# A change to a kernel

A Trainium2 kernel in Tile. Each change is traced through the code before it is run; then its result is given, and at the end why.

## The inputs

From the reference program:

~~~python
D_MODEL = 1024
BATCH = 1
SEQ = 2048
DEPTH = 2
CHUNK = 64
PLE_DIM = 256
N_A = DEPTH // 2
N_B = DEPTH - N_A
POOL_WINDOWS = (2, 4, 8, 16)
N_POOL_GROUPS = len(POOL_WINDOWS)
POOL_GROUP_DIM = D_MODEL // N_POOL_GROUPS
POOL_WMAX = max(POOL_WINDOWS)
SB_HEADS = 16
SB_HEAD_DIM = D_MODEL // SB_HEADS
SB_SCALE = SB_HEAD_DIM ** -0.5
Q_BLOCK = 128
EPS = 1e-6
kernel_name = "yoco_pool_stickbreaking_hybrid"
_drawn_inputs = setup_inputs
def setup_inputs(seed: int = 0) -> dict:
    key = jax.random.key(seed)
    ks = jax.random.split(key, 20)
    D, C = D_MODEL, POOL_GROUP_DIM
    f32 = jnp.float32
    def nrm(k, shape, fan_in, gain=1.0):
        return jax.random.normal(k, shape, f32) * (gain * fan_in ** -0.5)
    def gain(k, shape):
        return 1.0 + 0.05 * jax.random.normal(k, shape, f32)
    return {
        "x": jax.random.normal(ks[0], (BATCH, SEQ, D), f32),
        "p": jax.random.normal(ks[1], (DEPTH, BATCH, SEQ, PLE_DIM), f32),
        "a_norm": gain(ks[2], (N_A, D)),
        "a_w_in": nrm(ks[3], (N_A, D, 2 * D), D),
        "a_w_group": nrm(ks[4], (N_A, N_POOL_GROUPS, C, C), C),
        "a_scale": gain(ks[5], (N_A, D)),
        "a_w_out": nrm(ks[6], (N_A, D, D), D, 0.5),
        "kv_norm": gain(ks[7], (D,)),
        "w_kv": nrm(ks[8], (D, 2 * D), D),
        "k_norm": gain(ks[9], (SB_HEAD_DIM,)),
        "b_norm": gain(ks[10], (N_B, D)),
        "b_w_in": nrm(ks[11], (N_B, D, 2 * D), D),
        "b_q_norm": gain(ks[12], (N_B, SB_HEAD_DIM)),
        "b_w_out": nrm(ks[13], (N_B, D, D), D, 0.5),
        "ple_w": nrm(ks[14], (DEPTH, PLE_DIM, D), PLE_DIM, 0.5),
        "ple_gate_w": nrm(ks[15], (DEPTH, D, D), D),
    }
def setup_inputs(seed=0):
    import zlib
    import numpy as np
    out = dict(_drawn_inputs(seed))
    spreads = {}
    factors = {'a_norm': 3.169,
     'a_scale': 4.426,
     'kv_norm': 6.002,
     'k_norm': 8.0,
     'b_norm': 5.954,
     'b_q_norm': 8.0}
    for name, (base, spread) in spreads.items():
        noise = np.random.default_rng([zlib.crc32(name.encode()), seed]).standard_normal(out[name].shape)
        drawn = base * np.exp(spread * noise) if base else spread * noise
        out[name] = __import__('jax').numpy.asarray(drawn.astype(out[name].dtype))
    for name, factor in factors.items():
        out[name] = (out[name] * factor).astype(out[name].dtype)
    return out
~~~

## The kernel

This version passes the check below.

~~~python
from collections import deque
from contextlib import ExitStack
import concourse.bass as bass
import concourse.tile as tile
from concourse import mybir
from concourse._compat import with_exitstack
from concourse.masks import make_identity
F32 = mybir.dt.float32
F32R = mybir.dt.float32r
AF = mybir.ActivationFunctionType
ALU = mybir.AluOpType
AX = mybir.AxisListType
P = 128
D = 1024
S = 2048
KT = D // P
NH = 16
HD = 64
W5 = 512
WB = 256
NSUB = S // W5
EPS = 1e-6
WIN = (2, 4, 8, 16)
HALO = 16
UNITS = 9
LAG_T, LAG_G = 5, 7
def f(ap):
    return ap.bitcast(F32)
@with_exitstack
def trunk_kernel(ctx, tc, x, p, a_norm, wu_t, wz_a, w_group, a_scale, a_w_out, kv_norm, w_kv,
                 k_norm, b_norm, b_w_q, b_w_z, b_q_norm, b_w_out, ple_a, ple_b, gate_a, gate_b, out):
    nc = tc.nc
    V, A, G, T = nc.vector, nc.scalar, nc.gpsimd, nc.tensor
    cp = ctx.enter_context(tc.tile_pool(name="cp", bufs=1))
    dram = ctx.enter_context(tc.tile_pool(name="dram", bufs=1, space=bass.MemoryType.DRAM))
    ident = cp.tile([P, P], F32, name="ident")
    make_identity(nc, ident)
    ones = cp.tile([P, 1], F32, name="ones")
    V.memset(ones, 1.0)
    zeros = cp.tile([P, 1], F32, name="zeros")
    V.memset(zeros, 0.0)
    neghalf = cp.tile([P, 8], F32, name="neghalf")
    V.memset(neghalf, -0.5)
    rcnt = cp.tile([P, 4, HALO], F32, name="rcnt")
    for g, w in enumerate(WIN):
        V.memset(rcnt[:, g, :], 1.0 / w)
        for i in range(w - 1):
            V.memset(rcnt[:, g, i : i + 1], 1.0 / (i + 1))
    g_a = cp.tile([P, KT], F32, name="g_a")
    gains = cp.tile([P, 3 * KT], F32, name="gains")
    g_s, g_b, g_kv = (gains[:, i * KT : (i + 1) * KT] for i in range(3))
    gqk = cp.tile([P, 1], F32, name="gqk")
    gs = cp.tile([P, 2], F32, name="gs")
    halo = [[cp.tile([P, HALO], F32, name=f"halo{o}_{i}") for i in range(2)] for o in range(KT)]
    for o in range(KT):
        V.memset(halo[o][0], 0.0)
    def scratch(name, shape):
        return dram.tile(shape, F32, name=name)
    x2d = [[scratch(f"x2d{s}_{o}", [P, W5]) for o in range(KT)] for s in range(NSUB)]
    zd = [[scratch(f"zd{s}_{o}", [P, W5]) for o in range(KT)] for s in range(NSUB)]
    od = [[scratch(f"od{s}_{o}", [P, 2, W5]) for o in range(KT)] for s in range(NSUB)]
    qd = [[scratch(f"qd{s}_{m}", [P, 2, W5]) for m in range(NH // 2)] for s in range(NSUB)]
    kd = [[scratch(f"kd{s}_{m}", [P, 2, W5]) for m in range(NH // 2)] for s in range(NSUB)]
    vd = [[scratch(f"vd{s}_{b}", [8, P, 4, P]) for b in range(2)] for s in range(NSUB)]
    ve = [[scratch(f"ve{s}_{b}", [4, W5]) for b in range(2)] for s in range(NSUB)]
    pool = ctx.enter_context(tc.tile_pool(name="pool", bufs=2))
    psum = ctx.enter_context(tc.tile_pool(name="psum", bufs=2, space=bass.MemoryType.PSUM))
    def flat(tag, bufs, dt=F32):
        return lambda nm, dt=dt: pool.tile([P, W5], dt, tag=tag, name=nm, bufs=bufs)
    io = flat("io", 5)
    tmp_ = lambda nm: pool.tile([P, HALO + W5], F32, tag="tmp", name=nm, bufs=6)
    tmp = lambda nm: tmp_(nm)[:, 0:W5]
    row = flat("row", 6)
    keyt = flat("kk", 2, F32R)
    valt = flat("vv", 3, F32R)
    qryt = flat("q", 4, F32R)
    ppt = flat("pp", 9)
    pair = lambda nm: pool.tile([P, 2, W5], F32R, tag="act", name=nm, bufs=16)
    t4 = lambda nm: pool.tile([P, 2, W5], F32R, tag="t4", name=nm, bufs=3)
    att = lambda nm: pool.tile([P, 2, W5], F32R, tag="at", name=nm, bufs=3)
    state = {"solo": True, "turn": 0, "lo": 0}
    def bank(tag, nm):
        return psum.tile([P, W5], F32, tag=tag, name=nm)
    def dense():
        if not state["solo"]:
            return bank("psd", "psd")
        state["turn"] += 1
        return bank(("psd", "psl", "pso")[state["turn"] % 3], "psd")
    def turned():
        return bank("psa", "pst").rearrange("q (j t) -> q j t", j=4)
    def rsqrt_mean(out_ap, ss, n, tag):
        w = ss.shape[-1]
        ms = pool.tile([P, w], F32, tag=tag + "ms", name="ms")
        G.tensor_scalar(out=ms, in0=ss, scalar1=1.0 / n, scalar2=EPS, op0=ALU.mult, op1=ALU.add)
        G.tensor_tensor(out=out_ap, in0=ms, in1=neghalf[:, 0:w], op=ALU.pow)
    def split(pr, src, lo):
        A.copy(out=pr[:, 0], in_=src)
        lo.tensor_tensor(out=pr[:, 1], in0=src, in1=f(pr[:, 0]), op=ALU.subtract)
    once = {}
    plan = []
    wq = {"out": 0, "back": 0, "cap": 2, "by": nc.scalar}
    held = deque()
    def put_split(pr, raw, kts, gain):
        if gain is None:
            A.copy(out=pr[:, 0], in_=raw)
            state["lo"] += 1
            (G if state["lo"] % 3 else V).tensor_tensor(out=pr[:, 1], in0=raw, in1=f(pr[:, 0]), op=ALU.subtract)
            return
        for i, kt in enumerate(kts):
            g = gain[:, kt : kt + 1]
            A.activation(out=pr[:, 0, i], in_=raw[:, i], func=AF.Identity, scale=g)
            V.scalar_tensor_tensor(out=pr[:, 1, i], in0=raw[:, i], scalar=g, in1=f(pr[:, 0, i]),
                                   op0=ALU.mult, op1=ALU.subtract)
    def unit(key, src, kts, n, gain, keep):
        kk = len(kts)
        pr = pool.tile([P, 2, kk, n], F32R, tag="wpair", name="wpair", bufs=UNITS)
        if key in once:
            nc.sync.dma_start(out=f(pr), in_=once[key])
            return pr, kts
        raw = io("wraw").rearrange("q (k n) -> q k n", k=kk)
        wq["by"].dma_start(out=raw, in_=src[:, kts[0] : kts[-1] + 1])
        put_split(pr, raw, kts, gain)
        if keep:
            once[key] = scratch(f"once{len(once)}", [P, 2, kk, n])
            nc.sync.dma_start(out=once[key], in_=f(pr))
        return pr, kts
    def pump():
        while wq["out"] < len(plan) and wq["out"] - wq["back"] < wq["cap"]:
            key, src, kts, n, gain, keep = plan[wq["out"]]
            if src is None and key not in once:
                return
            held.append(unit(key, src, kts, n, gain, keep))
            wq["out"] += 1
    def take(n):
        pump()
        return [held.popleft() for _ in range(n)]
    def give_back():
        wq["back"] += 1
        pump()
    PAIRS = [(0, 1), (2, 3), (4, 5), (6, 7)]
    def plan_block(nm, src, b, gain=None, keep=False, order=PAIRS):
        for kts in order:
            plan.append(((nm, b, kts), None if src is None else src[b], kts, WB, gain, keep))
    def plan_wide(nm, src, b, gain):
        for kt in range(KT):
            plan.append(((nm, b, kt), src[b], (kt,), W5, gain, True))
    def plan_kvq(b):
        plan_wide("q", b_w_q, b, g_b)
        plan_wide("k", w_kv, b, g_kv)
        plan_wide("v", w_kv, 2 + b, g_kv)
    def plan_group(g):
        plan.append((("wg", g), w_group[g], (0, 1), WB, None, False))
    def plan_post():
        for b in range(4):
            plan_block("bo", b_w_out, b)
        for b in range(4):
            plan_block("bg", gate_b, b)
            plan_block("bl", ple_b, b, order=PAIRS[:1])
    for s in range(NSUB):
        if s == 0:
            plan_group(3)
            plan_group(2)
        for g in (3, 2, 1, 0):
            plan_block("za", wz_a, g, g_a, True)
            plan_block("wf", None, g)
            if s == 0 and g > 1:
                plan_group(g - 2)
        for b in range(4):
            plan_block("ao", a_w_out, b, order=PAIRS[::-1])
        for b in range(4):
            plan_block("ag", gate_a, b)
            plan_block("al", ple_a, b, order=PAIRS[:1])
        for b in range(4):
            plan_block("zb", b_w_z, b, g_b, True)
        plan_kvq(0)
        plan_kvq(1)
    for c in range(NSUB):
        plan_post()
    def product(ps, us, acts, c0, back):
        n = len(acts)
        i = 0
        for u, kts in us:
            for e, kt in enumerate(kts):
                hi, lo = (u[:, l, e, c0 : c0 + P] for l in range(2))
                T.matmul(ps, hi, acts[kt][:, 0], start=(i == 0), stop=False)
                yield
                T.matmul(ps, hi, acts[kt][:, 1], start=False, stop=False)
                yield
                i += 1
                T.matmul(ps, lo, acts[kt][:, 0], start=False, stop=(i == n))
                if back and e == len(kts) - 1:
                    give_back()
                yield
    def product2(pss, us, acts):
        n = sum(len(kts) for _, kts in us)
        i = [0, 0]
        for part, back in ((us[:-1], False), (us[-1:], True)):
            for k in range(2):
                for u, kts in part:
                    for e, kt in enumerate(kts):
                        hi, lo = (u[:, l, e, k * P : k * P + P] for l in range(2))
                        T.matmul(pss[k], hi, acts[kt][:, 0], start=(i[k] == 0), stop=False)
                        yield
                        T.matmul(pss[k], hi, acts[kt][:, 1], start=False, stop=False)
                        yield
                        i[k] += 1
                        T.matmul(pss[k], lo, acts[kt][:, 0], start=False, stop=(i[k] == n))
                        yield
        for _ in us:
            give_back()
    def fold(g):
        parts = {}
        raws = {}
        for h in range(2):
            for c in range(2):
                raws[c, h] = raw = io("uraw")
                nc.sync.dma_start(out=raw, in_=wu_t[2 * g + c, :, h * W5 : (h + 1) * W5])
        (wg, _), = take(1)
        for h in range(2):
            for c in range(2):
                raw = raws[c, h]
                hi, lo = ppt("uh", F32R), ppt("ul", F32R)
                A.copy(out=hi, in_=raw)
                V.tensor_tensor(out=lo, in0=raw, in1=f(hi), op=ALU.subtract)
                parts[c, h] = (hi, lo)
        for kts in PAIRS:
            ps = dense().rearrange("q (e n) -> q e n", e=2)
            for e, kt in enumerate(kts):
                ks = slice(kt % 4 * P, kt % 4 * P + P)
                for c in range(2):
                    for l, r in ((0, 0), (1, 0), (0, 1)):
                        T.matmul(ps[:, e], parts[c, kt // 4][l][:, ks], wg[:, r, c],
                                 start=(c == 0 and l == r), stop=(c == 1 and r == 1))
                        yield
            pr = att("wf").rearrange("q l (e n) -> q l e n", e=2)
            for e, kt in enumerate(kts):
                gn = g_a[:, kt : kt + 1]
                A.activation(out=pr[:, 0, e], in_=ps[:, e], func=AF.Identity, scale=gn)
                V.scalar_tensor_tensor(out=pr[:, 1, e], in0=ps[:, e], scalar=gn, in1=f(pr[:, 0, e]),
                                       op0=ALU.mult, op1=ALU.subtract)
            d = once["wf", g, kts] = scratch(f"wf{g}_{kts[0]}", [P, 2, 2, WB])
            nc.sync.dma_start(out=d, in_=f(pr))
        give_back()
    def bcast(r, nm):
        ps = turned()
        for j in range(4):
            T.transpose(ps[:, j, :], r[:, j : j + 1].to_broadcast([P, P]), ident)
        rb = pool.tile([P, W5], F32, tag="rb", name="rb" + nm, bufs=2)
        A.copy(out=rb, in_=ps.rearrange("q j t -> q (j t)"))
        return rb
    def token_norm(total, nm):
        ps = turned()
        for j in range(4):
            T.matmul(ps[:, 0, j : j + 1], total[:, j * P : (j + 1) * P], ones, start=True, stop=True)
        ss = pool.tile([P, 4], F32, tag="ss" + nm, name="ss")
        A.copy(out=ss, in_=ps[:, 0, 0:4])
        r = pool.tile([P, 4], F32, tag="r" + nm, name="r")
        rsqrt_mean(r, ss, D, nm)
        return r
    def gather_squares(ck, nm, o, src):
        if o == 0:
            ck[nm] = pool.tile([P, W5], F32, tag="acc", name="acc", bufs=1)
            A.activation(out=ck[nm], in_=src, func=AF.Square)
            return
        sq = tmp("sq")
        A.activation(out=sq, in_=src, func=AF.Square)
        G.tensor_tensor(out=ck[nm], in0=ck[nm], in1=sq, op=ALU.add)
    chunk = [{} for _ in range(NSUB)]
    first_x = []
    def load_first():
        for o in range(KT):
            xin = (qryt, ppt, keyt, valt)[(0, 2, 0, 3, 0, 2, 0, 3)[o]]("xin", F32)
            (nc.sync, nc.scalar)[o % 2].dma_start(out=xin, in_=x[o * P : (o + 1) * P, 0:W5])
            first_x.append(xin)
    def prep(s):
        ck = chunk[s]
        ck["x"] = []
        for o in range(KT):
            if s:
                xin = io("xin")
                nc.sync.dma_start(out=xin, in_=x[o * P : (o + 1) * P, s * W5 : (s + 1) * W5])
            else:
                xin = first_x[o]
            pr = pair("xp")
            split(pr, xin, G if s else V)
            ck["x"].append(pr)
            gather_squares(ck, "acc1", o, xin)
            yield
        r = token_norm(ck["acc1"], "x")
        yield
        ck["rb1"] = bcast(r, "x")
        yield
    def silu(ps, rb):
        zr, sg = tmp("zr"), tmp("sg")
        V.tensor_tensor(out=zr, in0=ps, in1=rb, op=ALU.mult)
        A.activation(out=sg, in_=zr, func=AF.Sigmoid)
        G.tensor_tensor(out=zr, in0=zr, in1=sg, op=ALU.mult)
        return zr
    def pooled(s, o, ps, zr):
        ck, g = chunk[s], o // 2
        win = WIN[g]
        ub, us = tmp_("ub"), tmp_("us")
        G.tensor_copy(out=ub[:, 0:HALO], in_=halo[o][s % 2])
        V.tensor_tensor(out=ub[:, HALO:], in0=ps, in1=ck["rb1"], op=ALU.mult)
        G.tensor_copy(out=halo[o][(s + 1) % 2], in_=ub[:, W5 : W5 + HALO])
        cur, lo, sh = ub, 0, 1
        while sh < win:
            lo += sh
            n = HALO + W5 - sh
            V.tensor_tensor(out=us[:, lo:][:, ::-1], in0=cur[:, lo:][:, ::-1], in1=cur[:, lo - sh : n][:, ::-1],
                            op=ALU.add)
            cur, sh = us, sh * 2
        if s == 0:
            t0 = pool.tile([P, HALO], F32, tag="t0", name="t0")
            V.tensor_tensor(out=t0, in0=us[:, HALO : 2 * HALO], in1=rcnt[:, g], op=ALU.mult)
        po = us[:, HALO:]
        V.scalar_tensor_tensor(out=po, in0=po, scalar=1.0 / win, in1=ub[:, HALO:], op0=ALU.mult, op1=ALU.subtract)
        if s == 0:
            V.tensor_tensor(out=po[:, 0:HALO], in0=t0, in1=ub[:, HALO : 2 * HALO], op=ALU.subtract)
        V.scalar_tensor_tensor(out=po, in0=po, scalar=g_s[:, o : o + 1], in1=zr, op0=ALU.mult, op1=ALU.mult)
        pr = pair("mp")
        split(pr, po, G)
        ck["m"][o] = pr
    def mixer(s):
        ck = chunk[s]
        ck["m"] = {}
        for g in (3, 2, 1, 0):
            us, zs = take(4), []
            for k in range(2):
                ps = dense()
                yield from product(ps, us, ck["x"], k * P, k)
                zs.append(silu(ps, ck["rb1"]))
            us = take(4)
            for k in range(2):
                ps = dense()
                yield from product(ps, us, ck["x"], k * P, k)
                pooled(s, 2 * g + k, ps, zs[k])
            if s == 0 and g > 1:
                yield from fold(g - 2)
    def out_steps(acts, residual):
        res = []
        for b in range(4):
            us = take(4)
            pss = [dense(), dense()] if b == 0 else []
            if pss:
                yield from product2(pss, us, acts)
            for k in range(2):
                xr = io("xr")
                nc.sync.dma_start(out=xr, in_=residual(2 * b + k))
                if pss:
                    ps = pss[k]
                else:
                    ps = dense()
                    yield from product(ps, us, acts, k * P, k)
                V.tensor_tensor(out=xr, in0=ps, in1=xr, op=ALU.add)
                pr = pair("x1")
                split(pr, xr, V if k else G)
                res.append(pr)
        return res
    def load_ple(l, c):
        ple = []
        for k in range(2):
            pin = io("pin")
            nc.sync.dma_start(out=pin, in_=p[l, k * P : (k + 1) * P, c * W5 : (c + 1) * W5])
            pr = pair("ple")
            split(pr, pin, V)
            ple.append(pr)
        return ple
    def gate_steps(x1, ple, put):
        for b in range(4):
            us, ul = take(4), take(1)
            pss = [dense(), dense()] if b == 0 else []
            if pss:
                yield from product2(pss, us, x1)
            for k in range(2):
                o = 2 * b + k
                xj = tmp("xj")
                G.tensor_tensor(out=xj, in0=f(x1[o][:, 0]), in1=f(x1[o][:, 1]), op=ALU.add)
                if pss:
                    ps = pss[k]
                else:
                    ps = dense()
                    yield from product(ps, us, x1, k * P, k)
                sg = tmp("sg")
                A.activation(out=sg, in_=ps, func=AF.Sigmoid)
                pl = dense()
                yield from product(pl, ul, ple, k * P, k)
                V.tensor_tensor(out=sg, in0=pl, in1=sg, op=ALU.mult)
                V.tensor_tensor(out=sg, in0=sg, in1=xj, op=ALU.add)
                put(o, sg)
    lag, late = [], []
    def settle():
        while late:
            late.pop(0)()
    def kvq(s, kind, b):
        ck = chunk[s]
        us = take(KT)
        for j in range(4):
            tk = slice(j * P, (j + 1) * P)
            ps = dense()
            for kt in range(KT):
                u = us[kt][0]
                for xh, wh in ((0, 0), (1, 0), (0, 1)):
                    T.matmul(ps, ck["x2"][kt][:, xh, tk], u[:, wh, 0], start=(kt == 0 and xh == wh),
                             stop=(kt == KT - 1 and wh == 1))
                    if j == 3 and wh:
                        give_back()
                    yield
                if lag and (j, kt) in ((1, 2), (1, 5), (2, 1), (2, 4)):
                    lag.pop(0)()
            rj = ck["r2"][:, j : j + 1]
            settle()
            (valued if kind == "v" else keyed)(s, kind, b, j, ps, rj)
    def valued(s, kind, b, j, ps, rj):
        vr = row("vr")
        A.activation(out=vr, in_=ps, func=AF.Identity, scale=rj)
        vs = tmp("vs")
        for lo, hi in ((0, 112), (112, P - 1)):
            nc.scalar.dma_start(out=vs[lo + 1 : hi + 1], in_=vr[lo:hi])
        if j:
            nc.scalar.dma_start(out=vs[0:1], in_=chunk[s]["vr"][P - 1 : P])
        elif s:
            nc.scalar.dma_start(out=vs[0:1], in_=ve[s - 1][b][3:4])
        else:
            V.memset(vs[0:1], 0.0)
        nc.scalar.dma_start(out=ve[s][b][j : j + 1], in_=vr[P - 1 : P])
        chunk[s]["vr"] = vr
        late.append(lambda: differences(s, b, j, vr, vs))
    def differences(s, b, j, vr, vs):
        G.tensor_tensor(out=vs, in0=vs, in1=vr, op=ALU.subtract)
        vs = vs.rearrange("q (h d) -> q h d", d=HD)
        vv = t4("vv").rearrange("q l (h d) -> q (l h d)", d=HD).rearrange("q (h l d) -> q h l d", l=2, d=HD)
        A.copy(out=vv[:, :, 0, :], in_=vs)
        V.tensor_tensor(out=vv[:, :, 1, :], in0=vs, in1=f(vv[:, :, 0, :]), op=ALU.subtract)
        nc.sync.dma_start(out=vd[s][b][:, :, j, :].rearrange("h q n -> q h n"), in_=f(vv).rearrange("q h e d -> q h (e d)"))
    def keyed(s, kind, b, j, ps, rj):
        qs = row("qs")
        q8 = qs.rearrange("q (h d) -> q h d", d=HD)
        A.activation(out=qs, in_=ps, func=AF.Identity, scale=rj)
        sq = tmp("sqq")
        A.activation(out=sq, in_=qs, func=AF.Square)
        ss = pool.tile([P, 8], F32, tag="ssq", name="ssq")
        V.tensor_reduce(out=ss, in_=sq.rearrange("q (h d) -> q h d", d=HD), op=ALU.add, axis=AX.X)
        rq = pool.tile([P, 8], F32, tag="rq", name="rq")
        rsqrt_mean(rq, ss, HD, "q")
        V.tensor_tensor(out=q8, in0=q8, in1=rq.unsqueeze(2).to_broadcast([P, 8, HD]), op=ALU.mult)
        rows = chunk[s].setdefault((kind, b), [])
        rows.append(qs)
        if j < 3:
            return
        def finish(m):
            pt = turned()
            for i in range(4):
                T.transpose(pt[:, i, :], rows[i][:, m * P : (m + 1) * P], ident)
            pt = pt.rearrange("q j t -> q (j t)")
            hl = t4("hl")
            if kind == "k":
                split(hl, pt, V)
            else:
                A.activation(out=hl[:, 0], in_=pt, func=AF.Identity, scale=gqk)
                V.scalar_tensor_tensor(out=hl[:, 1], in0=pt, scalar=gqk, in1=f(hl[:, 0]),
                                       op0=ALU.mult, op1=ALU.subtract)
            nc.sync.dma_start(out=(kd if kind == "k" else qd)[s][4 * b + m], in_=f(hl))
        for m in range(4):
            lag.append(lambda m=m: finish(m))
    def every(gen, n, side):
        i = 0
        for _ in gen:
            i += 1
            if i % n == 0:
                next(side, None)
            yield
    def put_x2(s):
        ck = chunk[s]
        ck["x2"] = []
        def put(o, t):
            nc.sync.dma_start(out=x2d[s][o], in_=t)
            pr = pair("x2")
            split(pr, t, V)
            ck["x2"].append(pr)
            gather_squares(ck, "acc2", o, t)
        return put
    def gate_z(s):
        ck = chunk[s]
        def put(o, zr):
            sg = tmp("sg")
            A.activation(out=sg, in_=zr, func=AF.Sigmoid)
            G.tensor_tensor(out=zr, in0=zr, in1=sg, op=ALU.mult)
            nc.sync.dma_start(out=zd[s][o], in_=zr)
        us = take(4)
        pss = [dense(), dense()]
        yield from product2(pss, us, ck["x2"])
        first = []
        for k in range(2):
            zr = row("zr")
            A.copy(out=zr, in_=pss[k])
            first.append(zr)
        ck["r2"] = token_norm(ck["acc2"], "y")
        for b in range(1, 4):
            us = take(4)
            for k in range(2):
                o = 2 * b + k
                ps = dense()
                for i, _ in enumerate(product(ps, us, ck["x2"], k * P, k)):
                    if o == 2 and i == 20:
                        ck["rb2"] = rb = bcast(ck["r2"], "y")
                        for e, zr in enumerate(first):
                            V.tensor_tensor(out=zr, in0=zr, in1=rb, op=ALU.mult)
                            put(e, zr)
                    yield
                zr = tmp("zr")
                V.tensor_tensor(out=zr, in0=ps, in1=ck["rb2"], op=ALU.mult)
                put(o, zr)
    marks = set()
    def first_part(s):
        ck = chunk[s]
        yield from mixer(s)
        x1 = yield from out_steps(ck["m"], lambda o: x[o * P : (o + 1) * P, s * W5 : (s + 1) * W5])
        ple = load_ple(0, s)
        yield from gate_steps(x1, ple, put_x2(s))
        ck["side"] = prep(s + 1) if s + 1 < NSUB else iter(())
        yield from every(gate_z(s), 48, ck["side"])
        for kind in "qkv":
            yield from every(kvq(s, kind, 0), 48, ck["side"])
        settle()
        marks.add((s, 0))
    def second_part(s):
        ck = chunk[s]
        for kind in "qkv":
            yield from every(kvq(s, kind, 1), 96, ck["side"])
        settle()
        for _ in ck["side"]:
            pass
        marks.add((s, 1))
    def post(c):
        og = []
        for h2 in range(KT):
            pr = last["pair"] if (c, h2) == (NSUB - 1, KT - 1) else None
            if pr is None:
                pr = pair("og")
                nc.sync.dma_start(out=f(pr), in_=od[c][h2])
            og.append(pr)
        x3 = yield from out_steps(og, lambda o: x2d[c][o])
        ple = load_ple(1, c)
        yield from gate_steps(x3, ple, lambda o, t: nc.sync.dma_start(
            out=out[o * P : (o + 1) * P, c * W5 : (c + 1) * W5], in_=t))
    def stream():
        yield from first_part(0)
        for c in range(NSUB):
            yield from second_part(c)
            if c < NSUB - 1:
                yield from first_part(c + 1)
        for c in range(NSUB - 1):
            yield from post(c)
    kept = []
    def keep(key, src, kts):
        raw = io("kraw").rearrange("q (k n) -> q k n", k=2)
        nc.sync.dma_start(out=raw, in_=src[:, kts[0] : kts[-1] + 1])
        pr = t4("kp").rearrange("q l (k n) -> q l k n", k=2)
        put_split(pr, raw, kts, None)
        d = scratch(f"once{len(once)}", [P, 2, 2, WB])
        nc.sync.dma_start(out=d, in_=f(pr))
        once[key] = d
    for b in range(4):
        for kts in PAIRS:
            kept.append((("bo", b, kts), b_w_out[b], kts))
            kept.append((("bg", b, kts), gate_b[b], kts))
        kept.append((("bl", b, PAIRS[0]), ple_b[b], PAIRS[0]))
    def load_q(c, h):
        qa, qb = qryt("qa"), qryt("qb")
        rows = qd[c][h // 2][h % 2 * HD : (h % 2 + 1) * HD]
        for l in range(2):
            nc.sync.dma_start(out=f(qa)[l * HD : (l + 1) * HD], in_=rows[:, l])
            nc.sync.dma_start(out=f(qb)[(1 - l) * HD : (2 - l) * HD], in_=rows[:, l])
        return qa, qb
    def load_k(kc, h):
        kk = keyt("kk")
        rows = kd[kc][h // 2][h % 2 * HD : (h % 2 + 1) * HD]
        for l in range(2):
            nc.sync.dma_start(out=f(kk)[l * HD : (l + 1) * HD], in_=rows[:, l])
        return kk
    def load_v(kc, h):
        vv = valt("vv").rearrange("q (k n) -> q k n", k=4)
        nc.sync.dma_start(out=f(vv), in_=vd[kc][h // 8][h % 8])
        return vv
    def load_ends(c, b):
        en = pool.tile([P, 4, 4], F32, tag="en", name="en")
        for j in range(4):
            nc.scalar.dma_start(out=en[:, :, j], in_=ve[c][b][j].rearrange("(m q) -> q m", q=P))
        return en
    last = {}
    ends = {}
    def front(st, j):
        w = (j + 1) * P if st["diag"] else W5
        r0 = W5 - w
        ps = bank("psl", "psl")
        qs = slice(j * P, (j + 1) * P)
        (qa, qb), kk = st["q"], st["k"]
        T.matmul(ps[:, :w], qa[:, qs], kk[:, :w], start=True, stop=False)
        T.matmul(ps[:, :w], qb[:, qs], kk[:, :w], start=False, stop=True)
        pp = ppt("pp")
        A.activation(out=pp[:, r0:], in_=ps[:, :w], func=AF.Sigmoid, scale=-1.0)
        if st["diag"]:
            G.affine_select(out=pp[:, W5 - P :], in_=pp[:, W5 - P :], pattern=[[-1, P]], compare_op=ALU.is_gt,
                            fill=1.0, base=0, channel_multiplier=1)
        V.tensor_tensor_scan(out=pp[:, r0:][:, ::-1], data0=pp[:, r0:][:, ::-1],
                             data1=zeros.to_broadcast([P, w]),
                             initial=1.0 if st["diag"] else st["carry"][j], op0=ALU.mult, op1=ALU.add)
        st["carry"][j] = pp[:, r0 : r0 + 1]
        st["a"].append((pp, r0))
    def turn(st, kt):
        j0 = kt if st["diag"] else 0
        pt = bank("psa", "psa")
        for j in range(j0, 4):
            pp, r0 = st["a"][j]
            T.transpose(pt[:, j * P : (j + 1) * P], pp[:, r0 + kt * P : r0 + (kt + 1) * P], ident)
        at = att("at")
        cs = slice(j0 * P, W5)
        A.copy(out=at[:, 0, cs], in_=pt[:, cs])
        V.tensor_tensor(out=at[:, 1, cs], in0=pt[:, cs], in1=f(at[:, 0, cs]), op=ALU.subtract)
        st["at"][kt] = at
    def gather(st, kt):
        cs = slice((kt if st["diag"] else 0) * P, W5)
        if st["diag"] and kt == 0:
            st["o"].append(bank("pso", "pso"))
        po, at, vv = st["o"][0], st["at"].pop(kt), st["v"]
        T.matmul(po[:, cs], vv[:, kt, :], at[:, 0, cs], start=(st["diag"] and kt == 0), stop=False)
        T.matmul(po[:, cs], vv[:, kt, :], at[:, 1, cs], start=False, stop=(st["last"] and kt == 3))
        if st["last"] and kt == 3:
            half, os, c, h2 = st["h"] % 2, st["os"], st["c"], st["h"] // 2
            mine, other = slice(half * HD, (half + 1) * HD), slice((1 - half) * HD, (2 - half) * HD)
            A.copy(out=os[mine], in_=po[other])
            V.tensor_tensor(out=os[mine], in0=po[mine], in1=os[mine], op=ALU.add)
            if half:
                gated(c, h2, os)
    def gated(c, h2, os):
        zt = io("zt")
        nc.sync.dma_start(out=zt, in_=zd[c][h2])
        for j in range(4):
            js = slice(j * P, (j + 1) * P)
            A.activation(out=os[:, js], in_=os[:, js], func=AF.Identity, bias=ends[c, h2 // 4][:, h2 % 4, j : j + 1])
        G.tensor_tensor(out=os, in0=os, in1=zt, op=ALU.mult)
        pr = t4("op")
        split(pr, os, G)
        if (c, h2) == (NSUB - 1, KT - 1):
            last["pair"] = pr
        else:
            nc.sync.dma_start(out=od[c][h2], in_=f(pr))
    slots = [(c, h, kc) for c in range(NSUB) for h in range(NH) for kc in range(c, -1, -1)]
    active, head = {}, {}
    run = stream()
    def until(mark):
        while mark not in marks:
            next(run)
    def begin(i):
        c, h, kc = slots[i]
        until((c, h // 8))
        if kc == c:
            if h % 8 == 0:
                ends[c, h // 8] = load_ends(c, h // 8)
            os = head["os"] if h % 2 else pool.tile([P, W5], F32, tag="os", name="os", bufs=2)
            head.clear()
            head.update(q=load_q(c, h), carry=[None] * 4, o=[], os=os)
        active[i] = dict(head, c=c, h=h, k=load_k(kc, h), diag=kc == c, last=kc == 0, a=[], at={})
    def begin_v(i):
        c, h, kc = slots[i]
        active[i]["v"] = load_v(kc, h)
    def rate(i):
        c = slots[min(i, len(slots) - 1)][0]
        return (66 * 24.0) / (64 * (c + 1) - (5 if c < NSUB - 1 else 0))
    nc.scalar.dma_start(out=g_a, in_=a_norm)
    start = fold(3)
    next(start)
    load_first()
    for dst, v in ((g_s, a_scale), (g_b, b_norm), (g_kv, kv_norm), (gs[:, 0:1], k_norm), (gs[:, 1:2], b_q_norm)):
        nc.scalar.dma_start(out=dst, in_=v)
    V.scalar_tensor_tensor(out=gqk, in0=gs[:, 1:2], scalar=HD ** -0.5, in1=gs[:, 0:1],
                           op0=ALU.mult, op1=ALU.mult)
    wq["by"] = nc.sync
    for _ in start:
        pass
    side = prep(0)
    for _ in range(4):
        next(side)
    wq["cap"] = UNITS
    second = fold(2)
    next(second)
    for _ in range(4):
        next(side)
    for _ in second:
        pass
    for _ in side:
        pass
    until((0, 0))
    state["solo"] = False
    begin(0)
    begin_v(0)
    for _ in range(24):
        next(run)
    owed = 0.0
    count = 0
    def fill(share):
        nonlocal owed, count
        owed += share
        while owed >= 1.0:
            next(run, None)
            owed -= 1.0
            count += 1
            if count % 36 == 0 and kept:
                keep(*kept.pop(0))
    for n in range(4 * len(slots) + LAG_G):
        i, j = divmod(n, 4)
        x_ = rate(i)
        i2, j2 = divmod(n - LAG_T, 4)
        if 0 <= i2 < len(slots):
            turn(active[i2], j2)
        if i < len(slots):
            if j == 0 and i + 1 < len(slots):
                begin(i + 1)
            if j == 3 and i + 1 < len(slots):
                begin_v(i + 1)
            front(active[i], j)
        fill(x_ / 2)
        i3, j3 = divmod(n - LAG_G, 4)
        if 0 <= i3 < len(slots):
            gather(active[i3], j3)
            if j3 == 3:
                active.pop(i3)
        fill(x_ / 2)
    for _ in run:
        pass
    state["solo"] = True
    for _ in post(NSUB - 1):
        pass
    assert not kept and wq["out"] == len(plan)
_OUTS = [((1024, 2048), 'float32')]
def _laid_out(inputs):
    import numpy as np
    def blocks(w, n):
        k, cols = w.shape
        return w.reshape(k // 128, 128, cols // n, n).transpose(2, 1, 0, 3)
    def column(v):
        return v.reshape(-1, 128).T
    a = {k: np.asarray(v) for k, v in inputs.items()}
    a_in, b_in = a["a_w_in"][0], a["b_w_in"][0]
    group = a["a_w_group"][0]
    return {
        "x": a["x"][0].T,
        "p": a["p"][:, 0].transpose(0, 2, 1),
        "a_norm": column(a["a_norm"][0]),
        "wu_t": a_in[:, :1024].T.reshape(8, 128, 1024),
        "wz_a": blocks(a_in[:, 1024:], 256),
        "a_w_group": np.concatenate([blocks(g, 256) for g in group]),
        "a_scale": column(a["a_scale"][0]),
        "a_w_out": blocks(a["a_w_out"][0], 256),
        "kv_norm": column(a["kv_norm"]),
        "w_kv": blocks(a["w_kv"], 512),
        "k_norm": column(np.tile(a["k_norm"], 2)),
        "b_norm": column(a["b_norm"][0]),
        "b_w_q": blocks(b_in[:, :1024], 512),
        "b_w_z": blocks(b_in[:, 1024:], 256),
        "b_q_norm": column(np.tile(a["b_q_norm"][0], 2)),
        "b_w_out": blocks(a["b_w_out"][0], 256),
        "ple_a": blocks(a["ple_w"][0], 256),
        "ple_b": blocks(a["ple_w"][1], 256),
        "gate_a": blocks(a["ple_gate_w"][0], 256),
        "gate_b": blocks(a["ple_gate_w"][1], 256),
    }
def kernel(**inputs):
    import numpy as _np
    import concourse.bacc as _bacc
    import concourse.tile as _tile
    from concourse import mybir as _mybir
    from concourse.bass_utils import run_bass_kernel_spmd as _run
    nc = _bacc.Bacc("TRN2", target_bir_lowering=False, num_devices=1)
    arrays, args = {}, []
    for name, a in _laid_out(inputs).items():
        a = _np.ascontiguousarray(a)
        arrays[f"in_{name}_dram"] = a
        args.append(nc.dram_tensor(f"in_{name}_dram", a.shape, _mybir.dt.from_np(a.dtype), kind="ExternalInput").ap())
    for i, (shape, dtype) in enumerate(_OUTS):
        dt = _mybir.dt.from_np(_np.dtype(dtype))
        args.append(nc.dram_tensor(f"out_{i}_dram", shape, dt, kind="ExternalOutput").ap())
    with _tile.TileContext(nc) as tc:
        trunk_kernel(tc, *args)
    r = _run(nc, [arrays], core_ids=[0])
    got = tuple(r.results[0][f"out_{i}_dram"] for i in range(len(_OUTS)))
    return _np.ascontiguousarray(got[0].T)[None]
~~~

## The check

Each version is built for the chip and then run in the instruction-level simulator with its race detector on. The run must end, and the outputs must be finite and agree with the reference within bounds. A version can fail by a data race, a semaphore race, a deadlock, NaN or inf, wrong values, a read of memory that it has not written, or a refusal by the build. The simulator fills memory that was never written with NaN and refuses most reads of bytes that still belong to an earlier tile. Tile gives a tile its slot at its first write; tiles of one tag take their slots in the order in which the code first writes them, while other ready work may be reordered; a deadlock over slots is found when the kernel is built.

## Change 1, to the kernel above

~~~diff
--- before.py
+++ after.py
@@ -37,8 +37,10 @@
     make_identity(nc, ident)
     ones = cp.tile([P, 1], F32, name="ones")
     V.memset(ones, 1.0)
-    zeros = cp.tile([P, 1], F32, name="zeros")
-    V.memset(zeros, 0.0)
+    floor = cp.tile([P, W5], F32, name="floor")
+    V.memset(floor, 0.0)
+    G.affine_select(out=floor[:, W5 - P :], in_=floor[:, W5 - P :], pattern=[[-1, P]], compare_op=ALU.is_gt,
+                    fill=1.0, base=0, channel_multiplier=1)
     neghalf = cp.tile([P, 8], F32, name="neghalf")
     V.memset(neghalf, -0.5)
     rcnt = cp.tile([P, 4, HALO], F32, name="rcnt")
@@ -67,7 +69,7 @@
     psum = ctx.enter_context(tc.tile_pool(name="psum", bufs=2, space=bass.MemoryType.PSUM))
     def flat(tag, bufs, dt=F32):
         return lambda nm, dt=dt: pool.tile([P, W5], dt, tag=tag, name=nm, bufs=bufs)
-    io = flat("io", 5)
+    io = flat("io", 4)
     tmp_ = lambda nm: pool.tile([P, HALO + W5], F32, tag="tmp", name=nm, bufs=6)
     tmp = lambda nm: tmp_(nm)[:, 0:W5]
     row = flat("row", 6)
@@ -98,7 +100,7 @@
         lo.tensor_tensor(out=pr[:, 1], in0=src, in1=f(pr[:, 0]), op=ALU.subtract)
     once = {}
     plan = []
-    wq = {"out": 0, "back": 0, "cap": 2, "by": nc.scalar}
+    wq = {"out": 0, "back": 0, "cap": 1, "by": nc.scalar}
     held = deque()
     def put_split(pr, raw, kts, gain):
         if gain is None:
@@ -157,22 +159,22 @@
             plan_block("bg", gate_b, b)
             plan_block("bl", ple_b, b, order=PAIRS[:1])
     for s in range(NSUB):
-        if s == 0:
-            plan_group(3)
-            plan_group(2)
         for g in (3, 2, 1, 0):
+            if s == 0:
+                plan_group(g)
             plan_block("za", wz_a, g, g_a, True)
             plan_block("wf", None, g)
-            if s == 0 and g > 1:
-                plan_group(g - 2)
         for b in range(4):
             plan_block("ao", a_w_out, b, order=PAIRS[::-1])
         for b in range(4):
             plan_block("ag", gate_a, b)
             plan_block("al", ple_a, b, order=PAIRS[:1])
+        if s + 1 == NSUB:
+            plan_kvq(0)
         for b in range(4):
             plan_block("zb", b_w_z, b, g_b, True)
-        plan_kvq(0)
+        if s + 1 < NSUB:
+            plan_kvq(0)
         plan_kvq(1)
     for c in range(NSUB):
         plan_post()
@@ -208,21 +210,23 @@
                         yield
         for _ in us:
             give_back()
-    def fold(g):
-        parts = {}
+    maps = {}
+    def fold_load(g):
+        maps[g] = parts = {}
         raws = {}
         for h in range(2):
             for c in range(2):
-                raws[c, h] = raw = io("uraw")
-                nc.sync.dma_start(out=raw, in_=wu_t[2 * g + c, :, h * W5 : (h + 1) * W5])
-        (wg, _), = take(1)
+                raws[c, h] = io("uraw")
+                nc.sync.dma_start(out=raws[c, h], in_=wu_t[2 * g + c, :, h * W5 : (h + 1) * W5])
         for h in range(2):
             for c in range(2):
-                raw = raws[c, h]
                 hi, lo = ppt("uh", F32R), ppt("ul", F32R)
-                A.copy(out=hi, in_=raw)
-                V.tensor_tensor(out=lo, in0=raw, in1=f(hi), op=ALU.subtract)
+                A.copy(out=hi, in_=raws[c, h])
+                V.tensor_tensor(out=lo, in0=raws[c, h], in1=f(hi), op=ALU.subtract)
                 parts[c, h] = (hi, lo)
+    def fold(g):
+        parts = maps.pop(g)
+        (wg, _), = take(1)
         for kts in PAIRS:
             ps = dense().rearrange("q (e n) -> q e n", e=2)
             for e, kt in enumerate(kts):
@@ -252,6 +256,8 @@
         ps = turned()
         for j in range(4):
             T.matmul(ps[:, 0, j : j + 1], total[:, j * P : (j + 1) * P], ones, start=True, stop=True)
+        return rooted(ps, nm)
+    def rooted(ps, nm):
         ss = pool.tile([P, 4], F32, tag="ss" + nm, name="ss")
         A.copy(out=ss, in_=ps[:, 0, 0:4])
         r = pool.tile([P, 4], F32, tag="r" + nm, name="r")
@@ -284,9 +290,19 @@
             pr = pair("xp")
             split(pr, xin, G if s else V)
             ck["x"].append(pr)
-            gather_squares(ck, "acc1", o, xin)
+            if s:
+                gather_squares(ck, "acc1", o, xin)
+            else:
+                sq = tmp("sq")
+                A.activation(out=sq, in_=xin, func=AF.Square)
+                if o == 0:
+                    sums = turned()
+                for j in range(4):
+                    tc.keep_in_program_order(
+                        T.matmul(sums[:, 0, j : j + 1], sq[:, j * P : (j + 1) * P], ones,
+                                 start=(o + j == 0), stop=(o == KT - 1 and j == 3)))
             yield
-        r = token_norm(ck["acc1"], "x")
+        r = token_norm(ck["acc1"], "x") if s else rooted(sums, "x")
         yield
         ck["rb1"] = bcast(r, "x")
         yield
@@ -325,18 +341,20 @@
         ck = chunk[s]
         ck["m"] = {}
         for g in (3, 2, 1, 0):
+            if s == 0 and g < 3:
+                yield from fold(g)
             us, zs = take(4), []
             for k in range(2):
                 ps = dense()
                 yield from product(ps, us, ck["x"], k * P, k)
                 zs.append(silu(ps, ck["rb1"]))
+            if s == 0 and g:
+                fold_load(g - 1)
             us = take(4)
             for k in range(2):
                 ps = dense()
                 yield from product(ps, us, ck["x"], k * P, k)
                 pooled(s, 2 * g + k, ps, zs[k])
-            if s == 0 and g > 1:
-                yield from fold(g - 2)
     def out_steps(acts, residual):
         res = []
         for b in range(4):
@@ -406,6 +424,8 @@
                     if j == 3 and wh:
                         give_back()
                     yield
+                if j == 0 and kt == 5 and "r2" not in ck:
+                    ck["r2"] = token_norm(ck["acc2"], "y")
                 if lag and (j, kt) in ((1, 2), (1, 5), (2, 1), (2, 4)):
                     lag.pop(0)()
             rj = ck["r2"][:, j : j + 1]
@@ -416,14 +436,14 @@
         A.activation(out=vr, in_=ps, func=AF.Identity, scale=rj)
         vs = tmp("vs")
         for lo, hi in ((0, 112), (112, P - 1)):
-            nc.scalar.dma_start(out=vs[lo + 1 : hi + 1], in_=vr[lo:hi])
+            nc.sync.dma_start(out=vs[lo + 1 : hi + 1], in_=vr[lo:hi])
         if j:
-            nc.scalar.dma_start(out=vs[0:1], in_=chunk[s]["vr"][P - 1 : P])
+            nc.sync.dma_start(out=vs[0:1], in_=chunk[s]["vr"][P - 1 : P])
         elif s:
-            nc.scalar.dma_start(out=vs[0:1], in_=ve[s - 1][b][3:4])
+            nc.sync.dma_start(out=vs[0:1], in_=ve[s - 1][b][3:4])
         else:
             V.memset(vs[0:1], 0.0)
-        nc.scalar.dma_start(out=ve[s][b][j : j + 1], in_=vr[P - 1 : P])
+        nc.sync.dma_start(out=ve[s][b][j : j + 1], in_=vr[P - 1 : P])
         chunk[s]["vr"] = vr
         late.append(lambda: differences(s, b, j, vr, vs))
     def differences(s, b, j, vr, vs):
@@ -487,22 +507,25 @@
             A.activation(out=sg, in_=zr, func=AF.Sigmoid)
             G.tensor_tensor(out=zr, in0=zr, in1=sg, op=ALU.mult)
             nc.sync.dma_start(out=zd[s][o], in_=zr)
-        us = take(4)
-        pss = [dense(), dense()]
-        yield from product2(pss, us, ck["x2"])
         first = []
-        for k in range(2):
-            zr = row("zr")
-            A.copy(out=zr, in_=pss[k])
-            first.append(zr)
-        ck["r2"] = token_norm(ck["acc2"], "y")
-        for b in range(1, 4):
+        if "r2" in ck:
+            ck["rb2"] = bcast(ck["r2"], "y")
+        else:
+            us = take(4)
+            pss = [dense(), dense()]
+            yield from product2(pss, us, ck["x2"])
+            for k in range(2):
+                zr = row("zr")
+                A.copy(out=zr, in_=pss[k])
+                first.append(zr)
+            ck["r2"] = token_norm(ck["acc2"], "y")
+        for b in range(1 if first else 0, 4):
             us = take(4)
             for k in range(2):
                 o = 2 * b + k
                 ps = dense()
                 for i, _ in enumerate(product(ps, us, ck["x2"], k * P, k)):
-                    if o == 2 and i == 20:
+                    if first and o == 2 and i == 20:
                         ck["rb2"] = rb = bcast(ck["r2"], "y")
                         for e, zr in enumerate(first):
                             V.tensor_tensor(out=zr, in0=zr, in1=rb, op=ALU.mult)
@@ -519,11 +542,14 @@
         ple = load_ple(0, s)
         yield from gate_steps(x1, ple, put_x2(s))
         ck["side"] = prep(s + 1) if s + 1 < NSUB else iter(())
-        yield from every(gate_z(s), 48, ck["side"])
+        if s + 1 < NSUB:
+            yield from every(gate_z(s), 48, ck["side"])
         for kind in "qkv":
             yield from every(kvq(s, kind, 0), 48, ck["side"])
         settle()
         marks.add((s, 0))
+        if s + 1 == NSUB:
+            yield from gate_z(s)
     def second_part(s):
         ck = chunk[s]
         for kind in "qkv":
@@ -586,7 +612,7 @@
     def load_ends(c, b):
         en = pool.tile([P, 4, 4], F32, tag="en", name="en")
         for j in range(4):
-            nc.scalar.dma_start(out=en[:, :, j], in_=ve[c][b][j].rearrange("(m q) -> q m", q=P))
+            nc.sync.dma_start(out=en[:, :, j], in_=ve[c][b][j].rearrange("(m q) -> q m", q=P))
         return en
     last = {}
     ends = {}
@@ -600,12 +626,9 @@
         T.matmul(ps[:, :w], qb[:, qs], kk[:, :w], start=False, stop=True)
         pp = ppt("pp")
         A.activation(out=pp[:, r0:], in_=ps[:, :w], func=AF.Sigmoid, scale=-1.0)
-        if st["diag"]:
-            G.affine_select(out=pp[:, W5 - P :], in_=pp[:, W5 - P :], pattern=[[-1, P]], compare_op=ALU.is_gt,
-                            fill=1.0, base=0, channel_multiplier=1)
-        V.tensor_tensor_scan(out=pp[:, r0:][:, ::-1], data0=pp[:, r0:][:, ::-1],
-                             data1=zeros.to_broadcast([P, w]),
-                             initial=1.0 if st["diag"] else st["carry"][j], op0=ALU.mult, op1=ALU.add)
+        least = floor[:, r0:][:, ::-1] if st["diag"] else floor[:, 0:1].to_broadcast([P, w])
+        V.tensor_tensor_scan(out=pp[:, r0:][:, ::-1], data0=pp[:, r0:][:, ::-1], data1=least,
+                             initial=1.0 if st["diag"] else st["carry"][j], op0=ALU.mult, op1=ALU.max)
         st["carry"][j] = pp[:, r0 : r0 + 1]
         st["a"].append((pp, r0))
     def turn(st, kt):
@@ -667,29 +690,21 @@
         active[i]["v"] = load_v(kc, h)
     def rate(i):
         c = slots[min(i, len(slots) - 1)][0]
-        return (66 * 24.0) / (64 * (c + 1) - (5 if c < NSUB - 1 else 0))
+        parts = 66 + (0, 0, -8, 8)[c]
+        return (parts * 24.0) / (64 * (c + 1) - (5 if c < NSUB - 1 else 0))
     nc.scalar.dma_start(out=g_a, in_=a_norm)
-    start = fold(3)
-    next(start)
+    fold_load(3)
+    pump()
     load_first()
+    wq["by"] = nc.sync
     for dst, v in ((g_s, a_scale), (g_b, b_norm), (g_kv, kv_norm), (gs[:, 0:1], k_norm), (gs[:, 1:2], b_q_norm)):
         nc.scalar.dma_start(out=dst, in_=v)
     V.scalar_tensor_tensor(out=gqk, in0=gs[:, 1:2], scalar=HD ** -0.5, in1=gs[:, 0:1],
                            op0=ALU.mult, op1=ALU.mult)
-    wq["by"] = nc.sync
-    for _ in start:
+    wq["cap"] = UNITS
+    for _ in fold(3):
         pass
-    side = prep(0)
-    for _ in range(4):
-        next(side)
-    wq["cap"] = UNITS
-    second = fold(2)
-    next(second)
-    for _ in range(4):
-        next(side)
-    for _ in second:
-        pass
-    for _ in side:
+    for _ in prep(0):
         pass
     until((0, 0))
     state["solo"] = False
@@ -781,7 +796,7 @@
     for i, (shape, dtype) in enumerate(_OUTS):
         dt = _mybir.dt.from_np(_np.dtype(dtype))
         args.append(nc.dram_tensor(f"out_{i}_dram", shape, dt, kind="ExternalOutput").ap())
-    with _tile.TileContext(nc) as tc:
+    with _tile.TileContext(nc, schedule_with_timeline_sim=True) as tc:
         trunk_kernel(tc, *args)
     r = _run(nc, [arrays], core_ids=[0])
     got = tuple(r.results[0][f"out_{i}_dram"] for i in range(len(_OUTS)))
~~~

### Trace

1. Inventory, in diff order.
- `zeros` [P,1] becomes `floor` [P,512], memset to 0 with an `affine_select` on its last 128 columns.
- `io` goes from 5 to 4 slots; the starting `cap` goes from 2 to 1.
- The plan order changes for the groups of s=0, and `plan_kvq(0)` moves before `zb` for s=3.
- `fold` splits into `fold_load` (4 `io`, 8 `pp` tiles) and `fold`; `rooted` is cut out of `token_norm`.
- `prep(0)` sums squares on the PE into one `psa` bank.
- `mixer` moves the folds. `kvq` may form `r2`. The `valued` and `load_ends` DMAs go to sync.
- `gate_z(3)` moves after mark (3,0), with a branch for a ready `r2`.
- The scan uses `max` with `floor`; `rate` changes; the start sequence is rewritten; `TileContext` gets a scheduling flag.

2. Space. `floor` adds 2048 bytes per partition, and `io` gives back one 512×4 = 2048. `zeros` also goes, so growth is not above zero. PSUM keeps four tags of two banks, 8 in all.

3. Is the mask the same under `max`? `floor` is 1.0 where row − col > 0 is false and 0 elsewhere. In a diagonal slot, j=0 has w=128 and r0=384, and j=3 has w=512 and r0=0. In both, `floor[:, r0:][:, ::-1]` has width w, and the last 128 columns of `floor` lie on the diagonal block. Going from the right, a masked column gives max(pp·1, 1) = 1, which the old fill gave. The next column gives max(pp·state, 0) = pp·state, since a sigmoid is not negative. Off the diagonal, `floor[:, 0:1]` is column 0, which holds 0. A sigmoid rounding slightly over 1 would shift a value by rounding only. Both tensor inputs are SBUF and start at partition 0, so no quadrant hazard arises. The values agree.

4. Who writes `floor` before the scan? The V memset covers all 512 columns, and the GpSimd select reads and rewrites 128 of them. Both are traced at the top, and Tile orders V to G to V.

5. Do the 32 matmuls of `sums` add correctly? At o=0, j=0, start is true. The Trainium skill's PSUM page says this clears the bits of the whole bank in the quadrants written; M=128 covers all four. Then j=1,2,3 have start false, find clear bits and overwrite their own columns. At o=1..7 all four columns find set bits and add. A reorder that put j=1 before the clear would break this, but each call is wrapped in `tc.keep_in_program_order`. The columns are disjoint and no second start hits the bank. `rooted` reads columns 0:4, all written. The helper's own body is not printed; its name and use state the order.

6. Does `sums` starve `psa`? It holds one of two banks through `prep(0)`. Nothing else calls `turned` there until `bcast`, which takes the second bank. The start sequence runs `fold(3)` before it, and that uses `dense`. No cycle.

7. Start slots. `fold_load(3)` fills exactly 4 `io` tiles, then traces their copies. `pump()` with cap 1 then takes a fifth for `wg3`, whose slot is freed by readers already traced. `load_first` uses `q` four times (o=0,2,4,6), `kk` twice (1,5) and `vv` twice (3,7). The bufs are 4, 2 and 3, and it touches no `pp`. The fold's 8 `pp` tiles fit in 9.

8. Does the plan match the takes for s=0? The plan runs wg3, za3×4, wf3×4, wg2, za2, wf2, wg1, za1, wf1, wg0, za0, wf0. The code runs `fold(3)` take 1, take 4, take 4, `fold(2)` take 1, take 4, take 4, and so on. `wf2` cannot be pumped before `once` has it; `pump` returns there with wg2 and four za2 held, 5 of 9. `fold(2)` takes wg2, sets the four keys, and `give_back` pumps on. At the take of wf2 every za2 unit has been given back, so four fit. g=1 and g=0 repeat this. No empty pop.

9. `fold_load(g-1)` in `mixer` sits after the z products. Are all four `io` slots reachable? Unit raws are consumed inside `unit`, and no `xr` is held in `mixer`. The 8 `pp` tiles of the previous fold had their last matmuls traced before this point. `xr` in `out_steps` holds one slot during a product, leaving three for pumped raws. That closes the smaller `io`.

10. s=3 plan: q, k, v of b=0, then zb, then q, k, v of b=1. The code runs `kvq(s, kind, 0)`, mark, `gate_z(s)`, then `second_part`. They match, and each `take(8)` is below UNITS.

11. Is `r2` there in time for s=3? It is formed at j=0, kt=5 of the first q, and `rj` is read after that j's loop. `acc2` was completed by `put_x2`; the single `acc` slot has no rival, as the side iterator is empty. In `gate_z(3)`, "r2" is present, so `rb2` is broadcast first, `first` stays empty, and the range is 0..3. All eight `zd[3]` are written.

12. Could `gated(3, h2)` be traced before `zd[3][h2]` is written, now that the mark comes first? That would be a read of unwritten DRAM. The worst case is a stream standing exactly at mark (3,0) at `begin` of the first c=3 slot. `gate_z` is 8 products × 24 = 192 yields. `gated(3,0)` comes at slot 7, kt 3, so n = 28+3+7 = 38 steps after the slot starts. The rate is 74·24/256 ≈ 6.94, so more than 260 yields have run. All 192 fit, and later pairs come 32 steps apart. Closed by `fill` and `rate`.

13. The totals of `rate`. One section is mixer 16, out 8, gate 10, z 8, kvq 24: 66 parts. For c=2 the z part is left out before the mark: 58 = 66−8. For c=3 it is 8+12+3·18 = 74. In that phase `post(2)` starts near part 56 of 74, long after c=2's last `gated`, a few steps in. `post(0)` and `post(1)` read older `od`. Mark (3,1) needs 480 yields, and about 860 have run by slot 31; `until` forces it anyway.

14. Sync DMAs in `valued`. The skill's DMA page says two DMAs on one queue are not ordered in completion, so does moving them lose anything? The reads of `ve[s-1]` and `vr` are of tiles whose writers were traced earlier, and Tile gives the semaphore waits. `vs` rows 1..112, 113..127 and 0 cover all 128. `row` slots: four k rows plus two `vr` make 6, and j=2 comes after the four `lag` pops. Holds.

15. The flag `schedule_with_timeline_sim=True` changes the order of ready work only so far as the printed lines show. Its code is not shown. Dependencies stay tracked, and the only order-sensitive flags are the pinned ones of step 5.

16. Weighing. No fault was reached. The riskiest new access is the read of `zd[3]` after an early mark, closed by the yields of `rate`. Next is the shared-bank sum, closed by the `start` on `o + j == 0` with pinned order. What remains is the two unseen builder features. The forecast is that the version passes.

Verdict before the run: it passes the check (chance of passing: 86 in 100).

### Result

The version passed the check. It also gave the right result on a Trainium2 chip.

## Why change 1 passed

A near version deadlocked:

~~~text
DeadlockException: Deadlock detected!
Tile x2_2358 (needed by I-2359, InstTensorCopy from kernel.py::97) is waiting for a slot of tag 'act' of pool 'pool' (bufs=16); all of that tag's slots are held by ple_1951, ple_1956, x1_1694, x1_1700, x1_1731, x1_1782, x1_1813, x1_1864, x1_1895, x1_1946, x2_2043, x2_2067, x2_2112, x2_2182, x2_2227, x2_2313.
If the tiles on a line above must be live at the same time, raise bufs= for their tag or give some of them another tag.
  line 784, in kernel: with _tile.TileContext(nc, linearize=True) as tc:
~~~

From that version to this one (the hunks that bear on the fault; 19 others are left out):

~~~diff
--- before.py
+++ after.py
@@ -782,5 +797,5 @@
         dt = _mybir.dt.from_np(_np.dtype(dtype))
         args.append(nc.dram_tensor(f"out_{i}_dram", shape, dt, kind="ExternalOutput").ap())
-    with _tile.TileContext(nc, linearize=True) as tc:
+    with _tile.TileContext(nc, schedule_with_timeline_sim=True) as tc:
         trunk_kernel(tc, *args)
     r = _run(nc, [arrays], core_ids=[0])
~~~

The tight place in the message is the tag `act`, `bufs=16`, inside `gate_steps`. Eight `x1` pairs and two `ple` pairs must survive until the products of o=7, because every gate product reads all eight `x1` and every `pl` product reads both `ple`. `put_x2` writes an `x2` pair per o, so through o=5 the total is 8+2+6 = 16. The seventh `x2` (o=6) is traced before `xj` and both products of o=7, which are the last readers of `x1` and `ple`.

The near version's message lists exactly this: eight `x1`, two `ple` and six `x2` hold the slots, and an InstTensorCopy (likely the `A.copy` of `split`) needs one more `x2`. With `linearize=True`, likely strict program order as the name says, the o=7 readers cannot pass the blocked copy, so no slot is ever released.

Here `schedule_with_timeline_sim=True` stands in its place. The o=7 reads of `x1` and `ple` do not depend on the seventh `x2`, so as ready work they may run first and release slots. The passing kernel had the same pairs and `bufs=16`, and plain `TileContext(nc)` protected it. That ready work may be reordered while the tiles of a tag keep their order is the stated rule of the check. The need for 17 slots is read from the code. The 19 hunks left out are not printed; the diff's heading says that they do not bear on the fault.

The trace in hindsight. The forecast was right, but the trace never counted the tag `act`, where the near version deadlocked. Steps 3, 5, 8, 11 and 12 close real risks, and their counts hold on recount. Step 15 is false in "the only order-sensitive flags are the pinned ones of step 5": `fold` also runs two accumulation groups, `ps[:, e]` for e=0 and 1, in one bank, each with its own start. By the skill's PSUM page, a second start while the first group is open would lose its partial sum. Step 15 also rested on unprinted scheduler code, and step 5 on the unprinted body of `keep_in_program_order`. The result settles both doubts for this build only; other schedules were not run.

To carry over. When a change touches how `TileContext` orders work, count the live tiles of each full tag at every first write in program order. If the slots can only be released by readers traced later, the kernel depends on reordering and deadlocks when linearized.
